# A change to a kernel

A Trainium2 kernel in Tile. Each change is traced through the code before it is run; then its result is given, and at the end why.

## The inputs

From the reference program:

~~~python
D_MODEL = 1024
BATCH = 1
SEQ = 1024
DEPTH = 1
HEAD_DIM = 64
D_MIX = D_MODEL
A_WIDTH = D_MIX // 4
A_HEADS = A_WIDTH // HEAD_DIM
B_WIDTH = D_MIX // 2
B_HEADS = B_WIDTH // HEAD_DIM
B_KV_HEADS = B_HEADS // 4
B_GROUP = B_HEADS // B_KV_HEADS
WINDOW = 128
C_WIDTH = D_MIX // 4
C_HEADS = C_WIDTH // HEAD_DIM
CHUNK = 64
D_FF = (11 * D_MODEL) // 4
CONV_WIDTH = 3
PLE_DIM = 256
ROPE_THETA = 10000.0
EPS = 1e-6
PART_SIZES = [A_WIDTH, A_WIDTH, A_WIDTH, A_WIDTH,
              B_WIDTH, B_KV_HEADS * HEAD_DIM, B_KV_HEADS * HEAD_DIM,
              C_WIDTH, C_WIDTH, C_WIDTH, C_WIDTH]
D_IN = int(sum(PART_SIZES))
SPLITS = [int(v) for v in np.cumsum(PART_SIZES)[:-1]]
kernel_name = "hybrid_hgrn2_swa_retention_trunk"
_drawn_inputs = setup_inputs
def setup_inputs(seed: int = 0) -> dict:
    key = jax.random.key(seed)
    ks = jax.random.split(key, 20)
    nrm = lambda k, shape, scale: jax.random.normal(k, shape, jnp.float32) * scale
    x = nrm(ks[0], (BATCH, SEQ, D_MODEL), 1.0)
    p = nrm(ks[1], (DEPTH, BATCH, SEQ, PLE_DIM), 1.0)
    offset = jax.random.randint(ks[2], (BATCH, 1), 0, 4096, dtype=jnp.int32)
    positions = (offset + jnp.arange(SEQ, dtype=jnp.int32)[None, :]).astype(jnp.int32)
    return {
        "x": x,
        "p": p,
        "positions": positions,
        "attn_norm": 1.0 + nrm(ks[3], (DEPTH, D_MODEL), 0.02),
        "w_in": nrm(ks[4], (DEPTH, D_MODEL, D_IN), D_MODEL ** -0.5),
        "hgrn_lb": nrm(ks[5], (DEPTH, A_WIDTH), 0.5),
        "hgrn_gnorm": 1.0 + nrm(ks[6], (DEPTH, A_WIDTH), 0.02),
        "attn_sinks": nrm(ks[7], (DEPTH, B_HEADS), 1.0),
        "w_out": nrm(ks[8], (DEPTH, D_MIX, D_MODEL), 0.5 * D_MIX ** -0.5),
        "ffn_norm": 1.0 + nrm(ks[9], (DEPTH, D_MODEL), 0.02),
        "w_gate": nrm(ks[10], (DEPTH, D_MODEL, D_FF), D_MODEL ** -0.5),
        "w_up": nrm(ks[11], (DEPTH, D_MODEL, D_FF), D_MODEL ** -0.5),
        "conv_w": nrm(ks[12], (DEPTH, CONV_WIDTH, D_FF), CONV_WIDTH ** -0.5),
        "conv_b": nrm(ks[13], (DEPTH, D_FF), 0.02),
        "w_down": nrm(ks[14], (DEPTH, D_FF, D_MODEL), 0.5 * D_FF ** -0.5),
        "ple_norm": 1.0 + nrm(ks[15], (DEPTH, D_MODEL), 0.02),
        "w_ple_gate": nrm(ks[16], (DEPTH, D_MODEL, D_MODEL), D_MODEL ** -0.5),
        "w_ple_proj": nrm(ks[17], (DEPTH, PLE_DIM, D_MODEL), 0.5 * PLE_DIM ** -0.5),
        "final_norm": 1.0 + nrm(ks[18], (D_MODEL,), 0.02),
    }
def setup_inputs(seed=0):
    import zlib
    import numpy as np
    out = dict(_drawn_inputs(seed))
    spreads = {}
    factors = {'attn_norm': 6.364,
     'hgrn_gnorm': 8.0,
     'attn_sinks': 200.0,
     'ffn_norm': 6.621,
     'conv_b': 21.901,
     'ple_norm': 200.0,
     'final_norm': 24.334,
     'p': 3.026,
     'w_ple_gate': 4.531,
     'w_ple_proj': 3.029}
    for name, (base, spread) in spreads.items():
        noise = np.random.default_rng([zlib.crc32(name.encode()), seed]).standard_normal(out[name].shape)
        drawn = base * np.exp(spread * noise) if base else spread * noise
        out[name] = __import__('jax').numpy.asarray(drawn.astype(out[name].dtype))
    for name, factor in factors.items():
        out[name] = (out[name] * factor).astype(out[name].dtype)
    return out
~~~

## The kernel

This version passes the check below.

~~~python
import functools
from contextlib import ExitStack
import numpy as np
import concourse.bass as bass
import concourse.tile as tile
from concourse import mybir
from concourse._compat import with_exitstack
F32 = mybir.dt.float32
F32R = mybir.dt.float32r
I32 = mybir.dt.int32
U8 = mybir.dt.uint8
AF = mybir.ActivationFunctionType
ALU = mybir.AluOpType
AX = mybir.AxisListType
PSUM = bass.MemoryType.PSUM
P = 128
T = 1024
D = 1024
KD = D // P
NC = T // P
NF = 22
EPS = 1e-6
H2 = 512
LEVELS = (1, 2, 4, 8, 16, 32, 64)
PIECES = ((0, 512), (512, 768), (768, 1024))
GROUPS = (5, 5, 5, 4, 3)
FT = ["af0", "aq0", "ai0", "af1", "aq1", "ai1", "ag0", "ck0", "cq0", "cv0", "ag1", "ck1", "cq1", "cv1",
      "bk", "bv", "bq0", "bq1", "bq2", "bq3", "cg0", "cg1"]
NS = 3
C_G1, C_G2, C_G3, C_G4 = 0, 8, 16, 24
C_CW, C_CB, C_GN, C_LB = 32, 32 + 66, 32 + 88, 32 + 90
N_SM = 32 + 92
TWO_PI = 2.0 * np.pi
def _parts():
    parts, rest = [], TWO_PI
    for _ in range(3):
        m, e = np.frexp(rest)
        p = np.ldexp(np.round(m * 256.0), int(e) - 8)
        parts.append(float(p))
        rest -= p
    parts.append(float(np.float32(rest)))
    return parts
PI_PARTS = _parts()
MAGIC = float(1.5 * 2**23)
PI_IN = float(np.nextafter(np.float32(np.pi), np.float32(0)))
DBG = []
@with_exitstack
def trunk(ctx: ExitStack, tc: tile.TileContext, a, out, dbg):
    nc = tc.nc
    V, S, G, TE = nc.vector, nc.scalar, nc.gpsimd, nc.tensor
    cp = ctx.enter_context(tc.tile_pool(name="const", bufs=1))
    big = ctx.enter_context(tc.tile_pool(name="big", bufs=16))
    wp = ctx.enter_context(tc.tile_pool(name="wp", bufs=2))
    ps = ctx.enter_context(tc.tile_pool(name="ps", bufs=1, space=PSUM))
    def dump(name, t):
        if name in dbg:
            nc.sync.dma_start(dbg[name], t.bitcast(F32) if t.dtype == F32R else t)
    def pg(name):
        return ps.tile([P, H2], F32, tag="g", bufs=3, name=name)
    def b1(name):
        return ps.tile([P, H2], F32, tag="b1", bufs=5, name=name)
    def half(h):
        return slice(h * H2, (h + 1) * H2)
    def chunk(c):
        return slice(c * P, (c + 1) * P)
    def split_w(raw, shape, name, e=V):
        hi = wp.tile(shape, F32R, tag="whi", bufs=2, name=f"wh_{name}")
        S.copy(hi, raw)
        lo = wp.tile(shape, F32R, tag="wlo", bufs=2, name=f"wl_{name}")
        e.tensor_tensor(out=lo, in0=raw, in1=hi.bitcast(F32), op=ALU.subtract)
        return hi, lo
    def load_w(src, nk, name, n=P, e=V):
        with tc.high_priority(offset=3000):
            raw = wp.tile([P, nk, n], F32, tag="wraw", bufs=1, name=f"wr_{name}")
            nc.sync.dma_start(raw, src)
            return split_w(raw, [P, nk, n], name, e)
    def mm3(o, wh, wl, xh, xl, first, last):
        TE.matmul(o, wh, xh, start=first, stop=False)
        TE.matmul(o, wh, xl, start=False, stop=False)
        TE.matmul(o, wl, xh, start=False, stop=last)
    ident = cp.tile([P, P], F32, name="ident")
    small = cp.tile([P, N_SM], F32, name="small")
    ones = cp.tile([P, 2], F32, name="ones")
    lmask = cp.tile([P, 8, P], U8, name="lmask")
    rmask = cp.tile([P, 4, P], F32, name="rmask")
    qdec = cp.tile([P, 2, P], F32, name="qdec")
    kdec = cp.tile([P, 4], F32, name="kdec")
    wmask = cp.tile([P, P], F32, name="wmask")
    tmask = cp.tile([P, 2, P], F32, name="tmask")
    rope = cp.tile([P, 2], F32, name="rope")
    sink = cp.tile([P, 8], F32, name="sink")
    nsink = cp.tile([P, 8], F32, name="nsink")
    rs1 = cp.tile([P, T], F32, tag="rs", bufs=1, name="rs1")
    G.memset(ones, 1.0)
    def col(i):
        return small[:, i:i + 1]
    def rsqrt(y, v, n, pool):
        h = pool.tile([P, n], F32, tag="rq_h", bufs=2, name="rq_h")
        t = pool.tile([P, n], F32, tag="rq_t", bufs=2, name="rq_t")
        V.tensor_scalar(out=t.bitcast(I32), in0=v.bitcast(I32), scalar1=1, scalar2=None,
                        op0=ALU.logical_shift_right)
        V.tensor_scalar(out=y.bitcast(I32), in0=t.bitcast(I32), scalar1=-1.0, scalar2=float(0x5F3759DF),
                        op0=ALU.mult, op1=ALU.add)
        V.tensor_scalar(out=h, in0=v, scalar1=-0.5, scalar2=None, op0=ALU.mult)
        for _ in range(3):
            V.tensor_tensor(out=t, in0=y, in1=y, op=ALU.mult)
            V.tensor_tensor(out=t, in0=t, in1=h, op=ALU.mult)
            V.scalar_tensor_tensor(out=y, in0=t, scalar=1.5, in1=y, op0=ALU.add, op1=ALU.mult)
    def rms_bc(acc, rs, cols, name, rest=None):
        n = (cols.stop - cols.start) // P
        pt = b1(f"ss_{name}")
        for c in range(n):
            ac = slice(cols.start + c * P, cols.start + (c + 1) * P)
            TE.matmul(pt[:, c:c + 1], acc[:, ac], ones[:, 0:1], start=True, stop=rest is None)
            if rest is not None:
                TE.matmul(pt[:, c:c + 1], rest[:, ac], ones[:, 0:1], start=False, stop=True)
        v = cp.tile([P, 8], F32, tag="rb_v", bufs=2, name=f"rb_v{name}")
        y = cp.tile([P, 8], F32, tag="rb_y", bufs=2, name=f"rb_y{name}")
        V.tensor_scalar(out=v[:, :n], in0=pt[:, :n], scalar1=1.0 / D, scalar2=EPS, op0=ALU.mult, op1=ALU.add)
        rsqrt(y[:, :n], v[:, :n], n, cp)
        for c0 in range(0, n, 4):
            pb = b1(f"rb_{name}")
            m = min(4, n - c0)
            for c in range(m):
                TE.matmul(pb[:, chunk(c)], y[:, c0 + c:c0 + c + 1].to_broadcast([P, P]), ident,
                          start=True, stop=True)
            if rs is None:
                return pb[:, :m * P]
            S.copy(rs[:, cols.start + c0 * P:cols.start + (c0 + m) * P], pb[:, :m * P])
    att = tc.tile_pool(name="att", bufs=1)
    ap = att.__enter__()
    xh, xl = [], []
    acc = ap.tile([P, T], F32, tag="zq", bufs=2, name="acc1")
    first = [[(pg if n * 2 + h < 3 else b1)(f"z_{FT[n]}{h}") for h in range(2)] for n in range(NS)]
    S.copy(ones[:, 1:2], ones[:, 0:1])
    idle = ap.tile([P, H2], F32, tag="st", bufs=2, name="idle")
    V.memset(idle, 0.0)
    pt = b1("idle")
    for _ in range(5):
        TE.matmul(pt[:, :256], idle[:, :P], idle[:, :256], start=True, stop=True)
    S.dma_start(small, a["small"])
    with tc.high_priority(offset=100000):
        xs = [ap.tile([P, T], F32, tag="zg", bufs=4, name=f"x{k}") for k in range(4)]
        xs += [ap.tile([P, T], F32, tag=t, bufs=1, name=f"x{4 + k}") for k, t in enumerate(("ob", "zo"))]
        both = ap.tile([P, 2, T], F32, tag="ob2", bufs=1, name="x67")
        xs += [both[:, k, :] for k in range(2)]
        for k in range(KD):
            x = xs[k]
            hi = big.tile([P, T], F32R, tag="big", name=f"xh{k}")
            lo = big.tile([P, T], F32R, tag="big", name=f"xl{k}")
            if k % 2 == 0:
                raw = ap.tile([P, 2, NS * P], F32, tag=("s0", "s1", "kt", "zt")[k // 2], bufs=1, name=f"wr_s{k}")
                nc.sync.dma_start(raw, a["w_first"][k // 2])
            for h in range(2):
                nc.sync.dma_start(x[:, half(h)], a["xT"][k][:, half(h)])
            if k % 2 == 0:
                wh, wl = split_w(raw, [P, 2, NS * P], f"s{k}")
            for h in range(2):
                S.mul(hi[:, half(h)], x[:, half(h)], col(C_G1 + k))
                V.scalar_tensor_tensor(out=lo[:, half(h)], in0=x[:, half(h)], scalar=col(C_G1 + k),
                                       in1=hi[:, half(h)].bitcast(F32), op0=ALU.mult, op1=ALU.subtract)
            if k == 0:
                S.square(acc, x)
            else:
                sq = ap.tile([P, T], F32, tag="zv", bufs=2, name=f"sq{k}")
                S.square(sq, x)
                (G if k < 6 else V).tensor_tensor(out=acc, in0=acc, in1=sq, op=ALU.add)
            xh.append(hi)
            xl.append(lo)
            for n in range(NS):
                for h in range(2):
                    w = slice(n * P, n * P + P)
                    mm3(first[n][h], wh[:, k % 2, w], wl[:, k % 2, w], hi[:, half(h)], lo[:, half(h)],
                        k == 0, k == KD - 1)
    for t, n in ((ident, "ident"), (rope, "rope"), (rmask, "rmask"), (qdec, "qdec"), (kdec, "kdec"), (wmask, "wmask"),
                 (tmask, "tmask")):
        S.dma_start(t, a[n])
    lm32 = ap.tile([P, 8, P], I32, tag="zF", bufs=1, name="lm32")
    S.dma_start(lm32, a["lmask"])
    G.tensor_copy(lmask, lm32)
    S.dma_start(sink, a["sinks"].to_broadcast([P, 8]))
    V.tensor_scalar(out=nsink, in0=sink, scalar1=-1.0, scalar2=None, op0=ALU.mult)
    def project(name, post):
        wh, wl = load_w(a["w_in"][FT.index(name) - NS], KD, name, e=G)
        os = [pg(f"z_{name}{h}") for h in range(2)]
        steps = [(h, k) for h in range(2) for k in range(KD)]
        if name == FT[-1]:
            steps = [(h, k) for k in range(KD) for h in range(2)]
        for n, (h, k) in enumerate(steps):
            mm3(os[h], wh[:, k, :], wl[:, k, :], xh[k][:, half(h)], xl[k][:, half(h)], k == 0, k == KD - 1)
            if n % 4 == 3 and n < 2 * KD - 1:
                yield 2.6
        post(os)
        yield 2.6
    def mixed_in(work, fill, ratio):
        owed = 0.0
        fill = iter(fill)
        for t in work:
            owed += t * ratio
            while owed > 0:
                g = next(fill, None)
                if g is None:
                    break
                owed -= g
        for _ in fill:
            pass
    def scaled(dst, o):
        for h in range(2):
            V.tensor_tensor(out=dst[:, half(h)], in0=o[h], in1=rs1[:, half(h)], op=ALU.mult)
    def zt(name, tag, bufs):
        return ap.tile([P, T], F32, tag=tag, bufs=bufs, name=name)
    def plain(o, name, tag, bufs):
        t = zt(name, tag, bufs)
        scaled(t, o)
        return t
    def transposed(src, name, evac):
        for h in range(2):
            pt = b1(f"{name}{h}")
            for c in range(4):
                TE.transpose(pt[:, chunk(c)], src[:, chunk(h * 4 + c)], ident)
            evac(h, pt.rearrange("p (c d) -> p c d", c=4))
    def token_major(src, name, tag, bufs):
        t = ap.tile([P, NC, P], F32, tag=tag, bufs=bufs, name=name)
        transposed(src, "t" + name, lambda h, pt: S.copy(t[:, h * 4:h * 4 + 4, :], pt))
        return t
    def gate(o, name):
        g = plain(o, name, "zg", 4)
        for h in range(2):
            S.activation(o[h], g[:, half(h)], AF.Sigmoid)
            V.tensor_tensor(out=g[:, half(h)], in0=o[h], in1=g[:, half(h)], op=ALU.mult)
        return g
    def head_out(po, dst):
        pv = po.rearrange("p (c d) -> p c d", c=NC)
        sq = ap.tile([P, NC, 64], F32, tag="kt", bufs=1, name="hsq")
        S.square(sq, pv)
        v = ap.tile([P, NC], F32, tag="hv", bufs=2, name="hv")
        y = ap.tile([P, NC], F32, tag="hy", bufs=2, name="hy")
        V.tensor_reduce(out=v, in_=sq, axis=AX.X, op=ALU.add)
        V.tensor_scalar(out=v, in0=v, scalar1=1.0 / 64, scalar2=EPS, op0=ALU.mult, op1=ALU.add)
        rsqrt(y, v, NC, ap)
        V.tensor_tensor(out=dst.rearrange("p c (e d) -> p (c e) d", e=2), in0=pv,
                        in1=y[:, :, None].to_broadcast([P, NC, 64]), op=ALU.mult)
    def states(kt, vt, decay, name):
        st = ap.tile([P, NC, 2, 64], F32, tag="st", bufs=2, name=f"st{name}")
        for hd in range(2):
            G.memset(st[hd * 64:hd * 64 + 64, :, 1 - hd, :], 0.0)
        yield st
        for c0 in (0, 4):
            n = min(4, NC - 1 - c0)
            pu = b1(f"u{name}")
            for c in range(n):
                TE.matmul(pu[:, chunk(c)], kt[:, c0 + c, :], vt[:, c0 + c, :], start=True, stop=True)
            for c in range(c0, c0 + n):
                for hd in range(2):
                    r = slice(hd * 64, hd * 64 + 64)
                    u = pu[r, (c - c0) * P + hd * 64:(c - c0) * P + hd * 64 + 64]
                    if c == 0:
                        V.tensor_copy(st[r, 1, hd, :], u)
                    else:
                        V.scalar_tensor_tensor(out=st[r, c + 1, hd, :], in0=st[r, c, hd, :], scalar=decay(hd, c),
                                               in1=u, op0=ALU.mult, op1=ALU.add)
            yield 0.9
    def mixed(zo, sT, kt, vt, q, decay, name):
        steps = states(kt, vt, decay, name)
        st = next(steps)
        yield from steps
        for h in range(2):
            po = b1(f"po{name}{h}")
            for c in range(h * 4, h * 4 + 4):
                o = po[:, chunk(c - h * 4)]
                if c:
                    TE.matmul(o, q[:, chunk(c)], st[:, c, :, :].rearrange("p e d -> p (e d)"), start=True, stop=False)
                for hd in range(2):
                    r = slice(hd * 64, hd * 64 + 64)
                    TE.matmul(o[:, r], sT[hd][:, chunk(c)], vt[:, c, r], start=c == 0, stop=c == 0 or hd == 1)
                yield 0.6
            head_out(po, zo[:, h * 4:h * 4 + 4, :])
    def split(src, gain, name, e=V, parts=1):
        hi, lo = [big.tile([P, T], F32R, tag="big", name=x + name) for x in "hl"]
        for i in range(parts):
            c = slice(i * T // parts, (i + 1) * T // parts)
            if gain is None:
                S.copy(hi[:, c], src[:, c])
                e.tensor_tensor(out=lo[:, c], in0=src[:, c], in1=hi[:, c].bitcast(F32), op=ALU.subtract)
            else:
                S.mul(hi[:, c], src[:, c], gain)
                V.scalar_tensor_tensor(out=lo[:, c], in0=src[:, c], scalar=gain, in1=hi[:, c].bitcast(F32),
                                       op0=ALU.mult, op1=ALU.subtract)
        return hi, lo
    def gated(zo, g, gain, name):
        def evac(h, pt):
            gv = g[:, half(h)].rearrange("p (c d) -> p c d", c=4)
            if gain is None:
                V.tensor_tensor(out=gv, in0=pt, in1=gv, op=ALU.mult)
            else:
                V.scalar_tensor_tensor(out=gv, in0=pt, scalar=gain, in1=gv, op0=ALU.mult, op1=ALU.mult)
        transposed(zo.rearrange("p c d -> p (c d)"), "g" + name, evac)
        dump("mix" + name, g)
        return g
    lbt = cp.tile([P, 2], F32, name="lbt")
    oml = cp.tile([P, 2], F32, name="oml")
    V.tensor_tensor(out=lbt, in0=small[:, C_LB:C_LB + 2], in1=small[:, C_LB:C_LB + 2], op=ALU.subtract)
    S.activation(lbt, lbt, AF.Exp)
    V.reciprocal(oml, lbt)
    V.tensor_tensor(out=lbt, in0=lbt, in1=oml, op=ALU.mult)
    V.tensor_tensor(out=lbt, in0=lbt, in1=lbt, op=ALU.subtract)
    V.tensor_scalar(out=oml, in0=lbt, scalar1=-1.0, scalar2=1.0, op0=ALU.mult, op1=ALU.add)
    def hgrn_f(j, of):
        f = zt(f"f{j}", "zf", 1)
        k = zt(f"k{j}", "zk", 2)
        scaled(f, of)
        S.activation(k, f, AF.Sigmoid, scale=-1.0)
        S.activation(f, f, AF.Sigmoid)
        V.tensor_scalar(out=k, in0=k, scalar1=oml[:, j:j + 1], scalar2=None, op0=ALU.mult)
        V.tensor_scalar(out=f, in0=f, scalar1=oml[:, j:j + 1], scalar2=lbt[:, j:j + 1], op0=ALU.mult, op1=ALU.add)
        return f, k
    def hgrn_q(j, o):
        q = ap.tile([P, 2, T], F32, tag=("qs", "ob2")[j], bufs=1, name=f"q{j}")
        for hd in range(2):
            r = slice(hd * 64, hd * 64 + 64)
            G.memset(q[r, 1 - hd, :], 0.0)
        for h in range(2):
            for hd in range(2):
                r = slice(hd * 64, hd * 64 + 64)
                V.tensor_tensor(out=q[r, hd, half(h)], in0=o[h][r], in1=rs1[r, half(h)], op=ALU.mult)
        return q
    def hgrn(j, zo, f, q, k, v):
        fs = zt(f"fs{j}", "zF", 1)
        sT = [zt(f"sa{j}{hd}", f"s{hd}", 1) for hd in range(2)]
        def odd(n, x):
            return x.rearrange("p e (b two m) -> p e b two m", two=2, m=LEVELS[n])[:, :, :, 1, :]
        def diagonal(h):
            for hd in range(2):
                r = slice(hd * 64, hd * 64 + 64)
                pt = b1(f"l{j}d{h}{hd}")
                for c in range(4):
                    tk = chunk(h * 4 + c)
                    TE.matmul(pt[:, chunk(c)], k[r, tk], q[r, hd, tk], start=True, stop=True)
                V.tensor_tensor(out=sT[hd][:, half(h)].rearrange("p (c t) -> p c t", c=4),
                                in0=pt.rearrange("p (c t) -> p c t", c=4),
                                in1=ident[:, None, :].to_broadcast([P, 4, P]), op=ALU.mult)
        def level(n, h):
            m = LEVELS[n]
            keys = 64 if m == 64 else P
            pt = b1(f"l{j}{n}{h}")
            for c in range(4):
                t0 = (h * 4 + c) * P
                TE.matmul(pt[:keys, chunk(c)], k[:, t0:t0 + keys], odd(n, q[:, :, t0:t0 + P]), start=True, stop=True)
            for hd in range(2):
                sv = sT[hd][:, half(h)].rearrange("p (c t) -> p c t", c=4)
                pv = pt.rearrange("p (c e t) -> p c e t", c=4, e=2)[:, :, hd, :]
                if m >= 32:
                    for x in range(0, P, 2 * m):
                        S.copy(sv[x:x + m, :, x + m:x + 2 * m], pv[x:x + m, :, x // 2:x // 2 + m])
                else:
                    V.copy_predicated(odd(n, sv), odd(n, lmask[:, n + 1:n + 2, :]).to_broadcast([P, 4, 64 // m, m]),
                                      pv.rearrange("p c (b m) -> p c b m", m=m))
        for h in range(2):
            diagonal(h)
            qv = q[:, :, half(h)]
            V.tensor_tensor(out=qv, in0=qv, in1=f[:, None, half(h)].to_broadcast([P, 2, H2]), op=ALU.mult)
            yield 1.75
        fm, off = f, 0
        for n, m in enumerate(LEVELS):
            nb = H2 // (2 * m)
            for h in range(2):
                level(n, h)
                fv = fm[:, 2 * nb * h:2 * nb * (h + 1)].rearrange("p (b two) -> p b two", two=2)
                qv = odd(n, q[:, :, half(h)])
                kv = k[:, half(h)].rearrange("p (b two m) -> p b two m", two=2, m=m)
                V.tensor_tensor(out=qv, in0=qv, in1=fv[:, None, :, 0:1].to_broadcast([P, 2, nb, m]), op=ALU.mult)
                G.tensor_tensor(out=kv[:, :, 0, :], in0=kv[:, :, 0, :], in1=fv[:, :, 1:2].to_broadcast([P, nb, m]),
                                op=ALU.mult)
                V.tensor_tensor(out=fs[:, off + nb * h:off + nb * h + nb], in0=fv[:, :, 0], in1=fv[:, :, 1],
                                op=ALU.mult)
                yield 1.5
            fm, off = fs[:, off:off + 2 * nb], off + 2 * nb
        vt = token_major(v, f"va{j}", "zv", 2)
        yield 0.9
        kt = token_major(k, f"ka{j}", "kt", 1)
        yield 0.9
        qp = zt(f"qp{j}", "zq", 2)
        for hd in range(2):
            r = slice(hd * 64, hd * 64 + 64)
            S.copy(qp[r], q[r, hd, :])
        yield from mixed(zo, sT, kt, vt, qp, lambda hd, c: fm[hd * 64:hd * 64 + 64, c:c + 1], f"a{j}")
    cosT = cp.tile([P, T], F32, name="cosT")
    sinT = cp.tile([P, T], F32, name="sinT")
    def rope_tables():
        pi = zt("posi", "zg", 4)
        ang = zt("ang", "ob", 1)
        n = zt("angn", "zg", 4)
        S.dma_start(pi.bitcast(I32), a["pos"].to_broadcast([P, T]))
        V.tensor_copy(ang, pi.bitcast(I32))
        V.tensor_scalar(out=ang, in0=ang, scalar1=rope[:, 0:1], scalar2=None, op0=ALU.mult)
        V.tensor_scalar(out=n, in0=ang, scalar1=float(1.0 / TWO_PI), scalar2=MAGIC, op0=ALU.mult, op1=ALU.add)
        V.tensor_scalar(out=n, in0=n, scalar1=MAGIC, scalar2=None, op0=ALU.subtract)
        for c in PI_PARTS:
            V.scalar_tensor_tensor(out=ang, in0=n, scalar=-c, in1=ang, op0=ALU.mult, op1=ALU.add)
        V.tensor_scalar(out=ang, in0=ang, scalar1=PI_IN, scalar2=-PI_IN, op0=ALU.min, op1=ALU.max)
        S.activation(sinT, ang, AF.Sin, scale=rope[:, 1:2])
        S.activation(n, ang, AF.Abs)
        V.tensor_scalar(out=n, in0=n, scalar1=-1.0, scalar2=float(np.pi / 2), op0=ALU.mult, op1=ALU.add)
        S.activation(cosT, n, AF.Sin)
        for t in (cosT, sinT):
            G.tensor_tensor(out=t, in0=t, in1=rs1, op=ALU.mult)
    def roped(o, name, tag, bufs):
        z = zt(name, tag, bufs)
        t = zt("t" + name, "ob" if name in ("ck0", "cq0") else "zf", 1)
        for h in range(2):
            for i in range(4):
                j = i ^ 1
                S.copy(t[32 * j:32 * j + 32, half(h)], o[h][32 * i:32 * i + 32])
            V.tensor_tensor(out=z[:, half(h)], in0=o[h], in1=cosT[:, half(h)], op=ALU.mult)
        G.tensor_tensor(out=t, in0=t, in1=sinT, op=ALU.mult)
        V.tensor_tensor(out=z, in0=z, in1=t, op=ALU.add)
        return z
    def retention(j, zo, k, q, v):
        sT = [zt(f"sc{j}{hd}", f"s{hd}", 1) for hd in range(2)]
        kt = ap.tile([P, NC, P], F32, tag="kt", bufs=1, name=f"kc{j}")
        def evac(h, pt):
            V.tensor_tensor(out=kt[:, h * 4:h * 4 + 4, :].rearrange("p c (e d) -> p c e d", e=2),
                            in0=pt.rearrange("p c (e d) -> p c e d", e=2),
                            in1=kdec[:, None, 2 * j:2 * j + 2, None].to_broadcast([P, 4, 2, 64]), op=ALU.mult)
        for h in range(2):
            for hd in range(2):
                r = slice(hd * 64, hd * 64 + 64)
                pt = b1(f"sc{j}{h}{hd}")
                for c in range(4):
                    tk = chunk(h * 4 + c)
                    TE.matmul(pt[:, chunk(c)], k[r, tk], q[r, tk], start=True, stop=True)
                V.tensor_tensor(out=sT[hd][:, half(h)].rearrange("p (c t) -> p c t", c=4),
                                in0=pt.rearrange("p (c t) -> p c t", c=4),
                                in1=rmask[:, 2 * j + hd:2 * j + hd + 1, :].to_broadcast([P, 4, P]), op=ALU.mult)
            yield 1.75
        qv = q.rearrange("p (c t) -> p c t", c=NC)
        G.tensor_tensor(out=qv, in0=qv, in1=qdec[:, j:j + 1, :].to_broadcast([P, NC, P]), op=ALU.mult)
        transposed(k, f"kc{j}", evac)
        yield 0.9
        vt = token_major(v, f"vc{j}", "zv", 2)
        yield 0.9
        yield from mixed(zo, sT, kt, vt, q, lambda hd, c: float((1.0 - 2.0 ** (-5.0 - (2 * j + hd))) ** P), f"c{j}")
    def window(k, vt, heads):
        ks2, kl = k
        todo = [(i, hd, n0) for i in range(4) for hd in range(2) for n0 in range(0, NC, 2)]
        live = {}
        def first(i, hd, n0):
            if hd == 0 and n0 == 0:
                live[i] = heads(i)
            if n0 == 0:
                live[i, hd] = [ap.tile([P, NC], F32, tag=t, bufs=2, name=f"{t}{i}{hd}") for t in ("bmx", "bden")]
            qs = live[i][0]
            mx, den = live[i, hd]
            r = slice(hd * 64, hd * 64 + 64)
            hh = i + 4 * hd
            pt = b1(f"sb{i}{hd}{n0}")
            pv = pt.rearrange("p (u b t) -> p u b t", u=2, b=2)
            sm = pv[:, :, 1, :]
            pr = ap.tile([P, 2, P], F32, tag="pr", bufs=2, name=f"pr{i}{hd}{n0}")
            for n in (n0, n0 + 1):
                ks = slice((n - 1) * P, (n + 1) * P) if n else slice(0, P)
                o = pv[:, n - n0, 0 if n else 1:, :]
                TE.matmul(o, qs[hd][:, chunk(n)], ks2[hd][:, ks], start=True, stop=False)
                TE.matmul(o, qs[hd][r, chunk(n)], kl[r, ks], start=False, stop=True)
            u0 = 0 if n0 else 1
            if not n0:
                V.tensor_tensor(out=sm[:, 0, :], in0=sm[:, 0, :], in1=wmask, op=ALU.add)
            V.copy_predicated(sm[:, u0:, :], lmask[:, 0:1, :].to_broadcast([P, 2 - u0, P]), pv[:, u0:, 0, :])
            V.tensor_reduce(out=mx[:, n0:n0 + 2], in_=sm, axis=AX.X, op=ALU.max)
            V.tensor_scalar(out=mx[:, n0:n0 + 2], in0=mx[:, n0:n0 + 2], scalar1=-0.125,
                            scalar2=nsink[:, hh:hh + 1], op0=ALU.mult, op1=ALU.min)
            for u in range(2):
                n = n0 + u
                S.activation(pr[:, u, :], sm[:, u, :], AF.Exp, bias=mx[:, n:n + 1], scale=0.125,
                             accum_out=den[:, n:n + 1])
            return pr
        def second(i, hd, n0, pr):
            tp = b1(f"tb{i}{hd}{n0}")
            pT = ap.tile([P, 2, 2, P], F32, tag="pT", bufs=3, name=f"pT{i}{hd}{n0}")
            for u in range(2):
                TE.transpose(tp[:, chunk(u)], pr[:, u, :], ident)
            for b in range(2):
                V.tensor_tensor(out=pT[:, b, :, :], in0=tp[:, :2 * P].rearrange("p (u t) -> p u t", u=2),
                                in1=tmask[:, b:b + 1, :].to_broadcast([P, 2, P]), op=ALU.mult)
            return pT
        def third(i, hd, n0, pT):
            r = slice(hd * 64, hd * 64 + 64)
            if n0 == 0:
                live["po"] = b1(f"pob{i}{hd}")
            po = live["po"]
            for u in range(2):
                n = n0 + u
                o = po[:, n * 64:n * 64 + 64]
                if n:
                    TE.matmul(o, pT[:, 0, u, :], vt[:, n - 1, r], start=True, stop=False)
                TE.matmul(o, pT[:, 1, u, :], vt[:, n, r], start=n == 0, stop=True)
            if n0 == NC - 2:
                mx, den = live[i, hd]
                hh = i + 4 * hd
                es = ap.tile([P, NC], F32, tag="bes", bufs=2, name=f"es{i}{hd}")
                S.activation(es, mx, AF.Exp, bias=sink[:, hh:hh + 1])
                V.tensor_tensor(out=den, in0=den, in1=es, op=ALU.add)
                V.reciprocal(den, den)
                V.tensor_tensor(out=live[i][1][:, :, r], in0=po.rearrange("p (c d) -> p c d", c=NC),
                                in1=den[:, :, None].to_broadcast([P, NC, 64]), op=ALU.mult)
        prs, pTs = {}, {}
        for x in range(len(todo) + 2):
            if x < len(todo):
                prs[x] = first(*todo[x])
                yield 0.65
            if 0 <= x - 1 < len(todo):
                pTs[x - 1] = second(*todo[x - 1], prs.pop(x - 1))
            if 0 <= x - 2:
                third(*todo[x - 2], pTs.pop(x - 2))
                yield 1.1
    def window_out(i, zo):
        hi = big.tile([P, T], F32R, tag="big", name=f"hmb{i}")
        lo = big.tile([P, T], F32R, tag="big", name=f"lmb{i}")
        def evac(h, pt):
            pt = pt.rearrange("p c d -> p (c d)")
            S.copy(hi[:, half(h)], pt)
            V.tensor_tensor(out=lo[:, half(h)], in0=pt, in1=hi[:, half(h)].bitcast(F32), op=ALU.subtract)
        transposed(zo.rearrange("p c d -> p (c d)"), f"mb{i}", evac)
        dump(f"mixb{i}", hi)
        return hi, lo
    with tc.high_priority(offset=100000):
        rms_bc(acc, rs1, slice(0, T), "x")
    got = {}
    def keep(name, fn):
        def post(o):
            got[name] = fn(o)
        return project(name, post)
    def tiles_of(*gens):
        for g in gens:
            yield from g
    def value(n, tag="zt", bufs=1):
        return keep(n, lambda o: plain(o, n, tag, bufs))
    def rot(n, tag):
        return keep(n, lambda o: roped(o, n, tag, 2))
    def gates(n):
        return keep(n, lambda o: gate(o, n))
    def out_tile(n, tag="zo"):
        return ap.tile([P, NC, P], F32, tag=tag, bufs=1, name=n)
    def gain(j):
        return small[:, C_GN + j:C_GN + j + 1]
    mix = []
    v = plain(first[2], "ai0", "zt", 1)
    f, k = hgrn_f(0, first[0])
    q = hgrn_q(0, first[1])
    z = out_tile("oa0")
    mixed_in(hgrn(0, z, f, q, k, v),
             tiles_of(keep("af1", lambda o: hgrn_f(1, o)), keep("aq1", lambda o: hgrn_q(1, o)),
                      value("ai1", "zq", 2), gates("ag0")), 1.3)
    mix.append(gated(z, got["ag0"], gain(0), "a0"))
    rope_tables()
    f, k = got["af1"]
    z = out_tile("oa1")
    mixed_in(hgrn(1, z, f, got["aq1"], k, got["ai1"]),
             tiles_of(rot("ck0", "zk"), rot("cq0", "zq"), value("cv0"), gates("ag1")), 1.3)
    mix.append(gated(z, got["ag1"], gain(1), "a1"))
    zc = [out_tile(f"oc{j}", ("zo", "zF")[j]) for j in range(2)]
    mixed_in(retention(0, zc[0], got["ck0"], got["cq0"], got["cv0"]),
             tiles_of(rot("ck1", "zk"), rot("cq1", "zq"), value("cv1")), 1)
    mixed_in(retention(1, zc[1], got["ck1"], got["cq1"], got["cv1"]),
             tiles_of(rot("bk", "zk"), value("bv"), rot("bq0", "zq")), 1)
    vb = token_major(got["bv"], "vb", "zv", 2)
    kl = ap.tile([P, T], F32R, tag="zv", bufs=2, name="kl")
    ks2 = [ap.tile([P, T], F32R, tag=f"s{hd}", bufs=1, name=f"kh{hd}") for hd in range(2)]
    for hd in range(2):
        r = slice(hd * 64, hd * 64 + 64)
        for x in (0, 64):
            S.copy(ks2[hd][x:x + 64], got["bk"][r])
        V.tensor_tensor(out=kl[r], in0=got["bk"][r], in1=ks2[hd][r].bitcast(F32), op=ALU.subtract)
    zb = [None] * 4
    def heads(i):
        q = []
        qs = ap.tile([P, 2, T], F32R, tag="qs", bufs=1, name=f"qs{i}")
        for hd in range(2):
            r = slice(hd * 64, hd * 64 + 64)
            o = slice(64 - hd * 64, P - hd * 64)
            t = qs[:, hd, :]
            S.copy(t[r], got[f"bq{i}"][r])
            V.tensor_tensor(out=t[o], in0=got[f"bq{i}"][r], in1=t[r].bitcast(F32), op=ALU.subtract)
            q.append(t)
        if i == 1:
            both = ap.tile([P, 2, NC, P], F32, tag="ob2", bufs=1, name="ob12")
            zb[1:3] = [both[:, x, :, :] for x in range(2)]
        elif i != 2:
            zb[i] = ap.tile([P, NC, P], F32, tag="zt" if i else "ob", bufs=1, name=f"ob{i}")
        return q, zb[i]
    mixed_in(window((ks2, kl), vb, heads),
             tiles_of(rot("bq1", "zq"), rot("bq2", "zq"), rot("bq3", "zq"), gates("cg0"), gates("cg1")), 1.0)
    mh = [split(mix[0], None, "a0", G), split(mix[1], None, "a1", G)]
    mh += [window_out(i, zb[i]) for i in range(4)]
    mh += [split(gated(zc[j], got[f"cg{j}"], None, f"c{j}"), None, f"c{j}") for j in range(2)]
    att.__exit__(None, None, None)
    fp = ctx.enter_context(tc.tile_pool(name="ffn", bufs=1))
    def rms_wide(acc, rs, name):
        for h in range(2):
            pt = b1(f"sw_{name}{h}")
            TE.matmul(pt, ones[:, 0:1].to_broadcast([P, P]), acc[:, half(h)], start=True, stop=True)
            tmp = fp.tile([P, T], F32, tag="cv", bufs=2, name=f"tw_{name}{h}")
            v, t, y = tmp[:, half(0)], tmp[:, half(1)], rs[:, half(h)]
            V.tensor_scalar(out=v, in0=pt, scalar1=-0.5 / D, scalar2=-0.5 * EPS, op0=ALU.mult, op1=ALU.add)
            S.activation(t, v, AF.Ln, scale=-2.0)
            S.activation(y, t, AF.Exp, scale=-0.5)
            V.tensor_tensor(out=t, in0=y, in1=y, op=ALU.mult)
            V.tensor_tensor(out=t, in0=t, in1=v, op=ALU.mult)
            V.scalar_tensor_tensor(out=y, in0=t, scalar=1.5, in1=y, op0=ALU.add, op1=ALU.mult)
    r = []
    r2 = []
    hs = []
    acc2 = fp.tile([P, T], F32, tag="gs", bufs=1, name="acc2")
    def sum_squares(acc, src, first, cols=slice(0, T), tag=("us", 1), e=G):
        if first:
            S.square(acc[:, cols], src[:, cols])
        else:
            sq = fp.tile([P, T], F32, tag=tag[0], bufs=tag[1], name="sq2")
            S.square(sq[:, cols], src[:, cols])
            e.tensor_tensor(out=acc[:, cols], in0=acc[:, cols], in1=sq[:, cols], op=ALU.add)
    for d in range(KD):
        wh, wl = load_w(a["w_out"][d], KD, f"wo{d}")
        if d % 2 == 0:
            r2.append(fp.tile([P, 2, T], F32, name=f"r{d}"))
        rt = r2[d // 2][:, d % 2, :]
        nc.sync.dma_start(rt, a["xT"][d])
        for h in range(2):
            o = pg(f"o{d}{h}")
            for k in range(KD):
                mm3(o, wh[:, k, :], wl[:, k, :], mh[k][0][:, half(h)], mh[k][1][:, half(h)], k == 0, k == KD - 1)
            V.tensor_tensor(out=rt[:, half(h)], in0=o, in1=rt[:, half(h)], op=ALU.add)
        dump(f"r{d}", rt)
        r.append(rt)
        hs.append(split(rt, col(C_G2 + d), f"h{d}", parts=1 + (d == KD - 1)))
        sum_squares(acc2, rt, d == 0)
    rs2 = cp.tile([P, T], F32, tag="rs", bufs=1, name="rs2")
    def mlp_up(f):
        g0, g1 = load_w(a["w_gu"][f, 0], KD, f"g{f}")
        u0, u1 = load_w(a["w_gu"][f, 1], KD, f"u{f}")
        og = [pg(f"g{f}{h}") for h in range(2)]
        ou = [b1(f"u{f}{h}") for h in range(2)]
        def mm(o, w0, w1, h, k):
            mm3(o[h], w0[:, k, :], w1[:, k, :], hs[k][0][:, half(h)], hs[k][1][:, half(h)], k == 0, k == KD - 1)
        if f == 0:
            for k in range(KD):
                for h in range(2):
                    mm(og, g0, g1, h, k)
        for o, w0, w1 in ((og, g0, g1), (ou, u0, u1))[f == 0:]:
            for h in range(2):
                for k in range(KD):
                    mm(o, w0, w1, h, k)
                if f == 0 and h == 0:
                    rms_wide(acc2, rs2, "r")
        gs = fp.tile([P, T], F32, tag="gs", bufs=1, name=f"gs{f}")
        cv = fp.tile([P, T], F32, tag="cv", bufs=2, name=f"cv{f}")
        us = fp.tile([P, T], F32, tag="us", bufs=1, name=f"us{f}")
        hi = fp.tile([P, T], F32R, tag="h3h", bufs=6, name=f"h3h{f}")
        lo = fp.tile([P, T], F32R, tag="h3l", bufs=6, name=f"h3l{f}")
        def w(j):
            return col(C_CW + 3 * f + j)
        for h in range(2):
            V.tensor_tensor(out=gs[:, half(h)], in0=og[h], in1=rs2[:, half(h)], op=ALU.mult)
        S.activation(cv, gs, AF.Identity, bias=col(C_CB + f), scale=w(2))
        V.scalar_tensor_tensor(out=cv[:, 1:], in0=gs[:, :T - 1], scalar=w(1), in1=cv[:, 1:],
                               op0=ALU.mult, op1=ALU.add)
        V.scalar_tensor_tensor(out=cv[:, 2:], in0=gs[:, :T - 2], scalar=w(0), in1=cv[:, 2:],
                               op0=ALU.mult, op1=ALU.add)
        S.activation(cv, cv, AF.Gelu_apprx_tanh)
        for h in range(2):
            V.tensor_tensor(out=us[:, half(h)], in0=ou[h], in1=rs2[:, half(h)], op=ALU.mult)
        V.tensor_tensor(out=us, in0=us, in1=cv, op=ALU.mult)
        S.copy(hi, us)
        V.tensor_tensor(out=lo, in0=us, in1=hi.bitcast(F32), op=ALU.subtract)
        return hi, lo
    def mlp_down(g, h3, after=None):
        n = len(h3)
        per = 2 if n <= 4 else 1
        for d in range(KD):
            if d % per == 0:
                wh, wl = load_w(a[f"w_dn{g}"][d // per], per * n, f"d{g}{d}")
            k0 = d % per * n
            for h in range(2):
                o = b1(f"d{g}{d}{h}")
                for k in range(n):
                    mm3(o, wh[:, k0 + k, :], wl[:, k0 + k, :], h3[k][0][:, half(h)], h3[k][1][:, half(h)],
                        k == 0, k == n - 1)
                V.tensor_tensor(out=r[d][:, half(h)], in0=o, in1=r[d][:, half(h)], op=ALU.add)
            if after:
                after(d)
    gs3 = []
    acc3 = []
    def after(d):
        if d == 0:
            acc3.append(fp.tile([P, T], F32, tag="gs", bufs=1, name="acc3"))
        gs3.append(split(r[d], col(C_G3 + d), f"p{d}", parts=1 + (d == KD - 1)))
        sum_squares(acc3[0], r[d], d == 0, tag=("cv", 2), e=G if d < 6 else V)
    def slots(dt, name, i):
        return fp.tile([P, T], dt, tag=("h3h", "h3l")[i % 2], bufs=6, name=name)
    wpp = []
    wpg = []
    def load_embedding():
        for i in range(2):
            raw = fp.tile([P, T], F32, tag="pl", bufs=1, name=f"wpp{i}")
            nc.sync.dma_start(raw, a["w_pp"][i])
            hi, lo = slots(F32R, f"wph{i}", 0), slots(F32R, f"wpl{i}", 1)
            S.copy(hi, raw)
            G.tensor_tensor(out=lo, in0=raw, in1=hi.bitcast(F32), op=ALU.subtract)
            hi, lo = [x.rearrange("p (d k c) -> p d k c", d=4, k=2) for x in (hi, lo)]
            wpp.extend((hi[:, d], lo[:, d]) for d in range(4))
        for d in range(KD):
            w = slots(F32, f"wpg{d}", d)
            nc.sync.dma_start(w, a["w_pg"][d])
            wpg.append(w.rearrange("p (k c) -> p k c", k=KD))
    def load_p(n, t0, t1):
        x, hi, lo = [fp.tile([P, 2, H2], dt, tag=t, bufs=1, name=f"{t}{n}")[:, :, :t1 - t0]
                     for dt, t in ((F32, "pl"), (F32R, "us"), (F32R, "px"))]
        nc.sync.dma_start(x, a["pT"][:, :, t0:t1])
        S.copy(hi, x)
        (G if n == 0 else V).tensor_tensor(out=lo, in0=x, in1=hi.bitcast(F32), op=ALU.subtract)
        return hi, lo
    f0 = 0
    for g, n in enumerate(GROUPS):
        h3 = [mlp_up(f) for f in range(f0, f0 + n)]
        last = g == len(GROUPS) - 1
        if last:
            load_embedding()
            parts = load_p(0, *PIECES[0])
        mlp_down(g, h3, after if last else None)
        f0 += n
    rs3 = cp.tile([P, T], F32, tag="rs", bufs=1, name="rs3")
    acc4 = fp.tile([P, T], F32, tag="gs", bufs=1, name="acc4")
    def embed(n, t0, t1, parts, before):
        c = slice(t0, t1)
        w = t1 - t0
        ph, pl = parts
        e = G if n else V
        ops, ogs = [], []
        def gate_in(d):
            t = fp.tile([P, T], F32, tag="cv", bufs=2, name=f"pt{d}{n}")[:, :w]
            V.tensor_tensor(out=t, in0=ogs[d], in1=rs3[:, c], op=ALU.mult)
            S.activation(t, t, AF.Sigmoid)
            V.tensor_tensor(out=t, in0=ops[d], in1=t, op=ALU.mult)
            V.tensor_tensor(out=r[d][:, c], in0=r[d][:, c], in1=t, op=ALU.add)
            if d < KD - 1:
                sum_squares(acc4, r[d], d == 0, c, ("cv", 2), V)
            else:
                V.tensor_tensor(out=t, in0=r[d][:, c], in1=r[d][:, c], op=ALU.mult)
                last_sq.append(t)
            S.mul(r[d][:, c], r[d][:, c], col(C_G4 + d))
        for d in range(KD):
            for i in range(len(ops), min(d + 1, KD)):
                ops.append(b1(f"pp{i}{n}")[:, :w])
                for k in range(2):
                    mm3(ops[i], wpp[i][0][:, k, :], wpp[i][1][:, k, :], ph[:, k, :], pl[:, k, :], k == 0, k == 1)
            with tc.high_priority(offset=600):
                g0, g1 = split_w(wpg[d], [P, KD, P], f"pg{d}{n}", e)
            og = pg(f"pg{d}{n}")[:, :w]
            for k in range(KD):
                mm3(og, g0[:, k, :], g1[:, k, :], gs3[k][0][:, c], gs3[k][1][:, c], k == 0, k == KD - 1)
            ogs.append(og)
            if n == 0 and d == 0:
                rms_wide(acc3[0], rs3, "p")
            if n and d == 1:
                before()
            if d:
                gate_in(d - 1)
        gate_in(KD - 1)
    def finish(n, t0, t1):
        c = slice(t0, t1)
        w = t1 - t0
        pb = rms_bc(acc4[:, c], None, slice(0, w), f"f{n}", last_sq[n])
        for d in range(0, KD, 2):
            V.tensor_tensor(out=r2[d // 2][:, :, c], in0=r2[d // 2][:, :, c],
                            in1=pb[:, None, :].to_broadcast([P, 2, w]), op=ALU.mult)
            nc.sync.dma_start(out[d:d + 2, :, c].rearrange("d p t -> p d t"), r2[d // 2][:, :, c])
    last_sq = []
    before = None
    for n, (t0, t1) in enumerate(PIECES):
        embed(n, t0, t1, parts if n == 0 else load_p(n, t0, t1), before)
        before = functools.partial(finish, n, t0, t1)
    before()
INV_FREQ = [float.fromhex(s) for s in (
    "0x1.0p+0 0x1.7ff222p-1 0x1.1feb34p-1 0x1.afd136p-2 0x1.43d136p-2 0x1.e5a846p-3 0x1.6c310ep-3 0x1.111aeep-3 "
    "0x1.99999ap-4 0x1.33281ap-4 0x1.ccab84p-5 0x1.59742ap-5 0x1.030dc6p-5 0x1.84869ep-6 0x1.235a72p-6 "
    "0x1.b4f7e4p-7 0x1.47ae14p-7 0x1.eb7360p-8 0x1.708938p-8 0x1.145ceep-8 0x1.9e7c70p-9 0x1.36d21ap-9 "
    "0x1.d22a50p-10 0x1.5d931cp-10 0x1.0624dep-10 0x1.892918p-11 0x1.26d42cp-11 0x1.ba2e4ap-12 0x1.4b96c0p-12 "
    "0x1.f1502ap-13 0x1.74eea6p-13 0x1.17a8e4p-13").split()]
def constants():
    t = np.arange(P)
    s = t[:, None]
    lm = np.zeros((P, 8, P), np.int32)
    for n, m in enumerate(LEVELS):
        lm[:, n + 1, :] = (s // (2 * m) == t // (2 * m)) & (s // m % 2 == 0) & (t // m % 2 == 1)
    gam = 1.0 - 2.0 ** (-5.0 - np.arange(4))
    rel = np.maximum(t - s, 0)
    rm = np.stack([np.where(t >= s, 0.125 * g ** rel, 0.0) for g in gam], 1)
    qd = np.zeros((P, 2, P))
    for j in range(2):
        for hd in range(2):
            qd[hd * 64:hd * 64 + 64, j, :] = gam[2 * j + hd] ** (t + 1.0)
    kd = 0.125 * gam[None, :] ** (127.0 - s)
    own = np.where(t <= s, 0.0, -1.0e30)
    lm[:, 0, :] = t > s
    tm = np.stack([s > t, s <= t], 1)
    ro = np.zeros((P, 2))
    ro[:, 0] = np.tile(INV_FREQ, 4)
    ro[:, 1] = np.where(t % 64 < 32, -1.0, 1.0)
    f = np.float32
    return {"ident": np.eye(P, dtype=f), "lmask": lm, "rmask": rm.astype(f),
            "qdec": qd.astype(f), "kdec": kd.astype(f), "wmask": own.astype(f), "tmask": tm.astype(f),
            "rope": ro.astype(f)}
def columns():
    base = dict(aq=0, af=256, ai=512, ag=768, bq=1024, bk=1536, bv=1664, cq=1792, ck=2048, cv=2304, cg=2560)
    cols = []
    for n in FT:
        b = base[n[:2]]
        if n[:2] == "bq":
            i = int(n[2])
            cols += list(range(b + 64 * i, b + 64 * i + 64)) + list(range(b + 64 * (i + 4), b + 64 * (i + 4) + 64))
        else:
            o = 128 * int(n[2]) if len(n) > 2 else 0
            cols += list(range(b + o, b + o + 128))
    return np.array(cols)
def mix_rows():
    def b(i):
        return [*range(256 + 64 * i, 320 + 64 * i), *range(512 + 64 * i, 576 + 64 * i)]
    return np.array([*range(0, 256), *b(0), *b(1), *b(2), *b(3), *range(768, 1024)])
def tiles(w):
    k, n = w.shape
    return w.reshape(k // P, P, n // P, P).transpose(2, 1, 0, 3)
def pairs(w):
    k, n = w.shape
    return w.reshape(k // (2 * P), 2, P, n).transpose(0, 2, 1, 3)
def cols(v):
    return v.reshape(-1, P).T
def layout(x, p, positions, attn_norm, w_in, hgrn_lb, hgrn_gnorm, attn_sinks, w_out, ffn_norm, w_gate, w_up, conv_w,
           conv_b, w_down, ple_norm, w_ple_gate, w_ple_proj, final_norm):
    cw = conv_w[0].reshape(3, NF, P).transpose(2, 1, 0).reshape(P, 3 * NF)
    a = {
        "xT": x[0].T.reshape(KD, P, T),
        "pT": p[0, 0].T.reshape(2, P, T).transpose(1, 0, 2),
        "pos": positions.reshape(1, T),
        "w_in": tiles(w_in[0][:, columns()])[NS:],
        "w_first": pairs(w_in[0][:, columns()[:NS * P]]),
        "w_out": tiles(w_out[0][mix_rows()]),
        "w_gu": np.stack([tiles(w_gate[0]), tiles(w_up[0])], 1),
        "w_pg": tiles(w_ple_gate[0]),
        "w_pp": tiles(w_ple_proj[0]).reshape(2, 4, P, 2, P).transpose(0, 2, 1, 3, 4).reshape(2, P, T),
        "sinks": attn_sinks.reshape(1, 8),
        "small": np.concatenate([cols(attn_norm[0]), cols(ffn_norm[0]), cols(ple_norm[0]), cols(final_norm), cw,
                                 cols(conv_b[0]), cols(hgrn_gnorm[0]), cols(hgrn_lb[0])], 1),
    }
    wd = tiles(w_down[0])
    f0 = 0
    for g, n in enumerate(GROUPS):
        per = 2 if n <= 4 else 1
        w = wd[:, :, f0:f0 + n, :].reshape(KD // per, per, P, n, P)
        a[f"w_dn{g}"] = w.transpose(0, 2, 1, 3, 4).reshape(KD // per, P, per * n, P)
        f0 += n
    a.update(constants())
    return {n: np.ascontiguousarray(v) for n, v in a.items()}
def kernel(**inputs):
    import concourse.bacc as _bacc
    from concourse.bass_utils import run_bass_kernel_spmd as _run
    nc = _bacc.Bacc("TRN2", target_bir_lowering=False, num_devices=1)
    arrays = layout(**{n: np.asarray(v) for n, v in inputs.items()})
    aps = {n: nc.dram_tensor(n, v.shape, mybir.dt.from_np(v.dtype), kind="ExternalInput").ap()
           for n, v in arrays.items()}
    out = nc.dram_tensor("out", (KD, P, T), F32, kind="ExternalOutput").ap()
    dbg = {n: nc.dram_tensor("dbg_" + n, s, F32, kind="ExternalOutput").ap() for n, s in DBG}
    with tile.TileContext(nc) as tc:
        trunk(tc, aps, out, dbg)
    r = _run(nc, [arrays], core_ids=[0])
    y = r.results[0]["out"]
    return np.ascontiguousarray(y.reshape(D, T).T).reshape(1, T, D)
~~~

## The check

Each version is built for the chip and then run in the instruction-level simulator with its race detector on. The run must end, and the outputs must be finite and agree with the reference within bounds. A version can fail by a data race, a semaphore race, a deadlock, NaN or inf, wrong values, a read of memory that it has not written, or a refusal by the build. The simulator fills memory that was never written with NaN and refuses most reads of bytes that still belong to an earlier tile. Tile gives a tile its slot at its first write; tiles of one tag take their slots in the order in which the code first writes them, while other ready work may be reordered; a deadlock over slots is found when the kernel is built. The race detector takes semaphore waits and drains, with what follows from them, as order. Queue order serves between TensorE's matmuls and transposes, except in the row-tile case below; on another engine it does not order a compute instruction's write after an earlier compute instruction's read, whatever the distance. It also counts as data races, when nothing orders them, two engines on one PSUM bank and 32-partition quadrant, reads included; two matmuls from different row tiles of one tiling mode into one bank and quadrant; and two Pool instructions in which different Q7 cores both read or both write the same 16 partitions, the cores being counted from each operand's start partition. A wait on an engine's compute instruction covers its earlier compute instructions. Most reads of SBUF or PSUM bytes last written under another tensor's name are refused, padding included.

## Change 1, to the kernel above

~~~diff
--- before.py
+++ after.py
@@ -441,7 +441,7 @@
         yield 0.9
         yield from mixed(zo, sT, kt, vt, q, lambda hd, c: float((1.0 - 2.0 ** (-5.0 - (2 * j + hd))) ** P), f"c{j}")
     def window(k, vt, heads):
-        ks2, kl = k
+        ks2, kl2 = k
         todo = [(i, hd, n0) for i in range(4) for hd in range(2) for n0 in range(0, NC, 2)]
         live = {}
         def first(i, hd, n0):
@@ -451,7 +451,6 @@
                 live[i, hd] = [ap.tile([P, NC], F32, tag=t, bufs=2, name=f"{t}{i}{hd}") for t in ("bmx", "bden")]
             qs = live[i][0]
             mx, den = live[i, hd]
-            r = slice(hd * 64, hd * 64 + 64)
             hh = i + 4 * hd
             pt = b1(f"sb{i}{hd}{n0}")
             pv = pt.rearrange("p (u b t) -> p u b t", u=2, b=2)
@@ -461,7 +460,7 @@
                 ks = slice((n - 1) * P, (n + 1) * P) if n else slice(0, P)
                 o = pv[:, n - n0, 0 if n else 1:, :]
                 TE.matmul(o, qs[hd][:, chunk(n)], ks2[hd][:, ks], start=True, stop=False)
-                TE.matmul(o, qs[hd][r, chunk(n)], kl[r, ks], start=False, stop=True)
+                TE.matmul(o, qs[hd][:, chunk(n)], kl2[hd][:, ks], start=False, stop=True)
             u0 = 0 if n0 else 1
             if not n0:
                 V.tensor_tensor(out=sm[:, 0, :], in0=sm[:, 0, :], in1=wmask, op=ALU.add)
@@ -564,13 +563,13 @@
     mixed_in(retention(1, zc[1], got["ck1"], got["cq1"], got["cv1"]),
              tiles_of(rot("bk", "zk"), value("bv"), rot("bq0", "zq")), 1)
     vb = token_major(got["bv"], "vb", "zv", 2)
-    kl = ap.tile([P, T], F32R, tag="zv", bufs=2, name="kl")
+    kl2 = [ap.tile([P, T], F32R, tag="st", bufs=2, name=f"kl{hd}") for hd in range(2)]
     ks2 = [ap.tile([P, T], F32R, tag=f"s{hd}", bufs=1, name=f"kh{hd}") for hd in range(2)]
     for hd in range(2):
         r = slice(hd * 64, hd * 64 + 64)
         for x in (0, 64):
             S.copy(ks2[hd][x:x + 64], got["bk"][r])
-        V.tensor_tensor(out=kl[r], in0=got["bk"][r], in1=ks2[hd][r].bitcast(F32), op=ALU.subtract)
+            V.tensor_tensor(out=kl2[hd][x:x + 64], in0=got["bk"][r], in1=ks2[hd][r].bitcast(F32), op=ALU.subtract)
     zb = [None] * 4
     def heads(i):
         q = []
@@ -588,7 +587,7 @@
         elif i != 2:
             zb[i] = ap.tile([P, NC, P], F32, tag="zt" if i else "ob", bufs=1, name=f"ob{i}")
         return q, zb[i]
-    mixed_in(window((ks2, kl), vb, heads),
+    mixed_in(window((ks2, kl2), vb, heads),
              tiles_of(rot("bq1", "zq"), rot("bq2", "zq"), rot("bq3", "zq"), gates("cg0"), gates("cg1")), 1.0)
     mh = [split(mix[0], None, "a0", G), split(mix[1], None, "a1", G)]
     mh += [window_out(i, zb[i]) for i in range(4)]
~~~

### Trace

1. The hunks, in order.
- `window` unpacks `ks2, kl2 = k`: a rename.
- `r` is removed from `first`.
- The second score matmul now contracts `qs[hd][:, chunk(n)]` with `kl2[hd][:, ks]` over 128 partitions instead of 64, into the same `b1` tile `pt`.
- `kl` (tag `zv`, bufs 2) becomes two `[P, T]` F32R tiles `kl0`, `kl1` under tag `st`, bufs 2. The subtract moves into the `x` loop and writes `kl2[hd][x:x + 64]`.
- The call passes `(ks2, kl2)`.

2. Is `r` still needed in `first`? The rest of `first` uses `qs`, `ks2`, `kl2`, `pv`, `sm`, `mx`, `den` and `hh`. The only `r` was in the replaced matmul, and `third` sets its own `r`, so no name is left dangling.

3. Slots of tag `st`. The write order is `idle`, `sta0`, `sta1`, `stc0`, `stc1`, `kl0`, `kl1`, on two slots.
- `kl0` takes the slot `stc0` frees; `kl1` takes the slot `stc1` frees.
- `stc1` is last read by `TE.matmul(o, q[:, chunk(c)], st[:, c, :, :]...` for c = 7 in `retention(1)`.
- Does that matmul wait on anything behind `kl1`? It needs `cq1`, `stc1` and a `b1` slot. `b1` tiles are first written in code order, so `poc11` precedes every `sb` tile of `window`.
- `ks2[hd]` already waits for `sc1{hd}` in tags `s0`, `s1`, which the same `mixed` call reads. The new wait points the same way.
- No `st` tile follows `kl1`, so no cycle forms.

4. Space. A `states` tile is `[P, NC, 2, 64]` F32: 8 × 2 × 64 × 4 = 4096 bytes per partition. `kl2[hd]` is 1024 × 4 = 4096 bytes. The tag does not grow. Tag `zv` keeps its two 4096-byte slots, with `vb` now its last tenant.

5. Who writes `kl2` before its first read? For each `hd` the loop runs x = 0 and x = 64, so partitions 0–63 and 64–127, all 1024 columns, are written under the new name. The matmul reads `[:, ks]`: columns 0–127 for n = 0, 0–255 for n = 1, 384–639 for n = 4, 768–1023 for n = 7. Every one of these is covered.

6. What the subtract reads, trip by trip.
- hd = 0, x = 0: `S.copy` writes `ks2[0][0:64]`, and the subtract reads `ks2[0][0:64]`, which is written.
- hd = 0, x = 64: it reads the same rows again and writes `kl0[64:128]`.
- hd = 1, x = 0: `r = slice(64, 128)`. `S.copy(ks2[hd][x:x + 64], got["bk"][r])` writes `ks2[1][0:64]` only. The subtract, now indented into the loop, follows at once with `in1=ks2[hd][r].bitcast(F32)`, that is `ks2[1][64:128]`.
- Have those rows been written? Their copy belongs to the trip x = 64, later in the code. Before the change the subtract stood after both copies.
- `kh1` has its slot from the x = 0 write. Partitions 64–127 of that `s1` slot were last written as `sc11` by `V.tensor_tensor(out=sT[hd][:, half(h)]...` in `retention(1)`, over all 128 partitions.
- Tile tracks dependencies in code order, so the x = 64 copy is a write after this read and is held behind it. No schedule fills the rows first. The read meets bytes last written under another tensor's name, which the check refuses.
- hd = 1, x = 64 would read properly written rows, but comes after.

7. Legality of the subtract. `in0` and `in1` both use slice `r`, so they start on the same partition. The Trainium skill ("VectorE: DVE Perf Modes") ties the hang and the NCC_IBIR297 refusal to SBUF inputs that start apart; these do not. The output starts at 0 or 64 with 64 partitions, shifted from its inputs in two trips. `heads` holds a VectorE write of this form, `out=t[o]` from inputs at `[r]`; that is support, not proof, so a small build risk stays.

8. The widened matmul. Both operands are F32R SBUF with K = 128 from partition 0. The output is 128 or 256 columns within one bank. Both matmuls of the group now use the full array, so queue order serves and no row tiles differ. The flags `start=True` then `start=False` are unchanged.
- Arithmetic: `qs[hd]` holds hi on `r` and lo on the other half, both written in `heads`. With the low key part on both halves the product becomes hi·kl + lo·kl, a harmless extra term.
- For hd = 1, `kl1[0:64]` would hold `bk` minus stale scores and be multiplied by the query's low part. This lies downstream of step 6.

9. Weighing. Slots, space, matmul flags and operand rules close in steps 3, 4, 7 and 8, with only a slight doubt about the build. The read of `ks2[1][64:128]` on the trip hd = 1, x = 0 precedes its write on every schedule and lands on `sc11`'s bytes. It comes before any window matmul, so it ranks above wrong values. The forecast is a refused read of another tile's data.

Verdict before the run: it reads memory that it has not written, or goes out of bounds (chance of passing: 3 in 100).

### Result

The version read memory that it had not written, or went out of bounds.

~~~text
RuntimeError: Attempt to read data for sbuf tensor kh1_2294 (id: 214) accessed memory that's potentially conflicting with
  - sc11_1934 (line 211, id: 182)
~~~

## Trying a fix

Step 6 found this fault: `kh1` is `ks2[1]`, and `sc11` is the earlier tenant of tag `s1`, whose bytes the subtract of trip hd = 1, x = 0 reads in partitions 64–127. A repair has to place both copies of a head before either subtract of that head.

~~~diff
--- before.py
+++ after.py
@@ -570,4 +570,5 @@
         for x in (0, 64):
             S.copy(ks2[hd][x:x + 64], got["bk"][r])
+        for x in (0, 64):
             V.tensor_tensor(out=kl2[hd][x:x + 64], in0=got["bk"][r], in1=ks2[hd][r].bitcast(F32), op=ALU.subtract)
     zb = [None] * 4
~~~

With a second `x` loop, both copies fill `ks2[hd]` before either subtract reads `ks2[hd][r]`, and both halves of `kl2[hd]` are still written. Slots and space do not change: the order under `st` stays `stc1`, `kl0`, `kl1`, at 4096 bytes each. The remaining risks are the partition-shifted VectorE output and the added query-low by key-low product, which should only sharpen the scores. A later hidden fault seems unlikely. Chance of passing: 91 in 100.

The patched version passed the check.

The run confirms that both copies of a head before its subtracts suffice in the simulator; the patched version was not run on a chip. The patch cures the fault and keeps the two `kl2` tiles and the widened matmul; only the subtract leaves the loop of the copies. That a repair "has to place both copies of a head before either subtract" is too wide: only rows `r` must be copied first, which for hd = 0 already held. The run does not separately measure the effect of the low-by-low product.

## Why change 1 failed

The check refuses most reads of bytes last written under another tensor's name. For such reads a slot that changes hands is therefore readable only in the rows that its new tenant has written, and holding the slot is not enough. Before the change the subtract stood after the `x` loop, so both copies came first for either value of hd.

By the code, a chip would also read stale scores into `kl1[0:64]`. These meet only the query's low part, in the matmul with `qs[hd][:, chunk(n)]`, so the logits of the four hd = 1 heads are perturbed by an amount that depends on those scores; whether it exceeds the bounds is not run.

The trace in hindsight. Step 6 decided it, by running the trip hd = 1, x = 0 on its own instead of letting hd = 0 stand for both. Step 7 leaned on a similar write in `heads` and left a build doubt open; the build accepted the partition-shifted output and the patched version's outputs passed in the simulator, which settles the doubt for the check, not for a chip. The patched version keeps the `st` tag and the widened matmul, and its pass agrees with steps 3, 4 and 8 on slots, space and arithmetic as far as the check goes. The stale `kl1[0:64]` of step 8 is a consequence of the same fault and is absent from the patched version.

To carry over. When an instruction moves into a loop that fills a tile piece by piece, compare on every trip the slice it reads (`r`) with the slices written so far (`x:x + 64`), for each value of the outer index; here hd = 0 is safe and hd = 1 is not.
